# A change to a kernel

A Trainium2 kernel in raw Bass. Each change is traced through the code before it is run; then its result is given, and at the end why.

## The inputs

From the reference program:

~~~python
D_MODEL = 2048
BATCH = 1
SEQ = 256
DEPTH = 2
CHUNK = 64
EPS = 1e-6
D_MIX = D_MODEL
D_LRU = D_MIX // 2
LRU_BLOCKS = 16
LRU_BLOCK = D_LRU // LRU_BLOCKS
CONV_WIDTH = 4
LRU_C = 8.0
HEAD_DIM = 64
N_Q_HEADS = (D_MIX - D_LRU) // HEAD_DIM
N_KV_HEADS = 2
Q_PER_KV = N_Q_HEADS // N_KV_HEADS
Q_DIM = N_Q_HEADS * HEAD_DIM
KV_DIM = N_KV_HEADS * HEAD_DIM
IN_COLS = 2 * D_LRU + Q_DIM + 2 * KV_DIM
WINDOW = 128
WINDOW_CHUNKS = WINDOW // CHUNK
S5_GROUP = 16
S5_GROUPS = D_MODEL // S5_GROUP
S5_STATE = 64
D_FF = 4 * D_MODEL
N_EVEN = (DEPTH + 1) // 2
N_ODD = DEPTH // 2
NEG_INF = -1e30
kernel_name = "hybrid_rglru_swa_sink_s5_trunk"
~~~

The reference program's inputs, by name, type and shape:

~~~text
x: float32 [1, 256, 2048]
mix_norm_e: float32 [1, 2048]
w_in_e: float32 [1, 2048, 3328]
conv_w: float32 [1, 4, 1024]
conv_b: float32 [1, 1024]
lru_wa: float32 [1, 16, 64, 64]
lru_ba: float32 [1, 1024]
lru_wx: float32 [1, 16, 64, 64]
lru_bx: float32 [1, 1024]
lru_lambda: float32 [1, 1024]
q_gain: float32 [1, 64]
k_gain: float32 [1, 64]
sinks: float32 [1, 16]
w_out_e: float32 [1, 2048, 2048]
mix_norm_o: float32 [1, 2048]
s5_lam_re: float32 [1, 128, 64]
s5_lam_im: float32 [1, 128, 64]
s5_log_step: float32 [1, 128]
s5_b_re: float32 [1, 128, 64, 16]
s5_b_im: float32 [1, 128, 64, 16]
s5_c_re: float32 [1, 128, 16, 64]
s5_c_im: float32 [1, 128, 16, 64]
s5_d: float32 [1, 2048]
w_glu: float32 [1, 2048, 4096]
ffn_norm: float32 [2, 2048]
w_up: float32 [2, 2048, 8192]
w_down: float32 [2, 8192, 2048]
~~~

## The kernel

This version passes the check below. Parts that the changes do not touch are left out, as marked.

~~~python
from contextlib import ExitStack, contextmanager
import math
import concourse.bass as bass
from concourse import mybir
F32 = mybir.dt.float32
F32R = mybir.dt.float32r
ACT = mybir.ActivationFunctionType
ALU = mybir.AluOpType
AX = mybir.AxisListType
P = 128
D = 2048
L = 256
KC = D // P
EPS = 1e-6
DL = D // 2
LC = DL // P
NKV = 2
NH = 2 * LC + NKV
HD = 64
# ... lines 20 to 25 left out
UK = 4
NU = KC // UK
TW = 2 * P
# ... lines 29 to 44 left out
P_GT = P_XB + 4
P_OUT = P_GT + 4
# ... lines 47 to 51 left out
GATE0 = ATT0 + 2 * LC
G_MIX0, G_MIX1, G_FF0, G_FF1, C_D, C_CW, C_CB = 0, 16, 32, 48, 64, 80, 112
# ... lines 54 to 57 left out
class Tally:
    def __init__(self, sem, value=0):
        self.sem, self.start, self.count, self.seen = sem, value, 0, 0
# ... lines 61 to 66 left out
    def inc(self, ins):
        ins.then_inc(self.sem, 1)
        self.skip(1)
    def wait(self, eng, n=1):
        self.skip(n)
        eng.wait_ge(self.sem, self.value)
# ... lines 73 to 86 left out
def trunk_kernel(nc, x, mix_norm_e, w_in_e, conv_w, conv_b, lru_wa, lru_ba, lru_wx, lru_bx, lru_lambda,
                 q_gain, k_gain, sinks, w_out_e, mix_norm_o, s5_lam_re, s5_lam_im, s5_log_step,
                 s5_b_re, s5_b_im, s5_c_re, s5_c_im, s5_d, w_glu, ffn_norm, w_up, w_down, out):
    w_in, w_out, w_gl = w_in_e[0], w_out_e[0], w_glu[0]
    ctx = ExitStack()
    with ctx:
        def sb(name, shape, dt=F32, on=ctx):
            return on.enter_context(nc.sbuf_tensor(name, shape, dt))
        def sem(name):
            return ctx.enter_context(nc.semaphore(name))
# ... lines 97 to 103 left out
        with ExitStack() as o:
            xc = sb("xc", [P, LC, L], on=o)
            lr = sb("lr", [P, LC, L], on=o)
# ... lines 107 to 111 left out
        A2 = sb("A2", [P, KC, 2 * L], F32R)
        raw = sb("raw", [P, NU, UK, TW])
        Wh = sb("Wh", [P, NU, UK, TW], F32R)
        Wl = sb("Wl", [P, NU, UK, TW], F32R)
# ... lines 116 to 137 left out
        with ExitStack() as o:
            lt = sb("lt", [P, LC, L], on=o)
        qT = sb("qT", [P, LC, L])
        kvT = sb("kvT", [P, 2, L])
        with ExitStack() as o:
            li = sb("li", [P, LC, L], on=o)
        xb = sb("xb", [P, LC, L + 3])
        gT = sb("gT", [P, LC, L])
# ... lines 146 to 153 left out
        cross = sb("cross", [P, 2, 2, L])
# ... lines 155 to 176 left out
        ls = sb("ls", [P, 6, LC])
        am = sb("am", [P, 2, 6, NCH])
        ps = ctx.enter_context(nc.psum_tensor("ps", [P, 4, 512], F32))
        px = ctx.enter_context(nc.psum_tensor("px", [P, 4, 512], F32))
# ... lines 181 to 189 left out
        landed = [sem(f"landed{s}") for s in range(NU)]
# ... lines 191 to 202 left out
        lo_split = sem("lo_split")
        unit_done = sem("unit_done")
        crossed = sem("crossed")
        pair_read = sem("pair_read")
        hid_ready = sem("hid_ready")
        op_hi = sem("op_hi")
        a1_ready = sem("a1_ready")
        a2_ready = sem("a2_ready")
# ... lines 211 to 221 left out
        s5_exp = sem("s5_exp")
        s5_arg = sem("s5_arg")
        s5_small = sem("s5_small")
        lru_sp = sem("lru_sp")
        xb_ready = sem("xb_ready")
        g_ready = sem("g_ready")
# ... lines 228 to 233 stand in the diff
        lru_h = sem("lru_h")
        lru_y = sem("lru_y")
        qk_sq = sem("qk_sq")
        qk_sum = sem("qk_sum")
        qk_var = sem("qk_var")
        qk_root = sem("qk_root")
# ... lines 240 to 250 left out
        p_copied = sem("p_copied")
# ... lines 252 to 285 left out
        def steps_of(c):
            return slice(TPC * c, TPC * c + TPC)
        def win_bank():
            return px[:, 0, :]
        def ct_bank():
            return px[:, 2, 0:2 * HD].rearrange("p (k n) -> p k n", k=2)
        def k_bank():
            return px[:, 1, 0:HD].rearrange("p (t h) -> p t h", t=TPC)
        def v_bank():
            return px[:, 0, :].rearrange("p (t k n) -> p t k n", t=TPC, k=2)
        def y_bank():
            return px[:, 2, 0:L].rearrange("p (t n) -> p t n", t=TPC)
        def rho_bank():
            return px[:, 1, :].rearrange("p (t k n) -> p t k n", t=TPC, k=2)
        def g_bank():
            return px[:, 3, :].rearrange("p (t k n) -> p t k n", t=TPC, k=2)
        def glu_unit(u):
            s, h = divmod(u, 2)
            return s, (P_GLU + h) % 2
        def cos_of(c):
            return slot[:, c % NSLOT, S_COS:S_SIN].rearrange("p (t n) -> p t n", t=TPC).unsqueeze(2)\
                .to_broadcast([P, TPC, 2, NC4])
# ... lines 308 to 313 stand in the diff
            return px[:, half // 2, (half % 2) * L:(half % 2) * L + L]
        def out_before(j):
            return {6: range(5), 7: range(5, 6), 8: range(6, 8)}[j]
        def sum_bank(n):
            return px[:, 0 if n == 3 else 3, 0:L]
        def prepared_at(c):
# ... lines 320 to 322 left out
        def double_pairs(eng, n_pairs, body, *per_pair, first=0, last=0):
            for j in range(first):
                body(j, j % 2)
            mid = (n_pairs - first - last) // 2
            if mid:
                with trips(eng, mid, *per_pair) as i:
                    body(i * 2 + first, 0)
                    body(i * 2 + (first + 1), 1)
            for j in range(n_pairs - last, n_pairs):
                body(j, j % 2)
        @block.sync
        def _(sp):
            def load_pair(g, wide, row0, col0, turn=0):
                for s in range(NU):
                    if not (isinstance(g, int) and g == 0):
                        sp.wait_ge(lo_split, (g - 1) * NU + (s + 1))
                    src = wide[bass.ds(row0 + (s + turn) % NU * UK * P, UK * P), bass.ds(col0, TW)]
                    sp.dma_start(raw[:, s], src.rearrange("(c p) n -> p c n", p=P)).then_inc(landed[s], 16)
            def load_mlp(g0, layer, quarters=QTR):
                with sp.Fori(0, quarters) as q:
                    with sp.Fori(0, 8) as j:
                        load_pair(q * 16 + j + g0, w_up[layer], 0, q * D + j * TW)
                    with sp.Fori(0, 8) as j:
                        load_pair(q * 16 + j + (g0 + 8), w_down[layer], q * D, j * TW)
            def load_x(b):
                sp.dma_start(xin[:, :, bass.ts(b, 512)], x[0].rearrange("(a p) d -> p a d", p=P)[:, :, bass.ts(b, 512)])\
                    .then_inc(x_loaded[b], 16)
            def load_first(u):
                s, h = divmod(u, 2)
                if u >= NU:
                    sp.wait_ge(lo_split, u - NU + 1)
                src = w_in[s * UK * P:(s + 1) * UK * P, QKV0 + h * TW:QKV0 + (h + 1) * TW]
                sp.dma_start(raw[:, u % NU], src.rearrange("(c p) n -> p c n", p=P)).then_inc(landed[u % NU], 16)
# ... lines 356 to 363 left out
            for u in range(NU, 2 * NU):
                load_first(u)
            load_pair(P_Q + 2, w_in, 0, 2 * TW + QKV0)
            sp.wait_ge(zeroed, 1)
            for k, w in enumerate((lru_wa, lru_wx)):
                for h in range(2):
                    half = slice(64 * h, 64 * h + 64)
                    sp.dma_start(wax[half, k, :, half],
                                  w[0].rearrange("(c h) i j -> h i c j", h=2)[h]).then_inc(wax_loaded, 16)
# ... lines 373 to 380 stand in the diff
                load_pair(j + g, w_up[0], 0, j * TW + (QTR - 1) * D)
            for j in range(2):
                load_pair(g + 8 + j, w_down[0], (QTR - 1) * D, j * TW)
            sp.wait_ge(unit_done, (g + 8) * NU)
            def load_slot(c):
                if c >= NSLOT:
                    sp.wait_ge(s5_y, c - NSLOT + 1)
                sp.dma_start(slot[:, c % NSLOT, :], par_d[c]).then_inc(slot_loaded[c % NSLOT], 16)
            sp.wait_ge(kd_stored, 16)
            for j in range(2, 8):
                load_pair(g + 8 + j, w_down[0], (QTR - 1) * D, j * TW)
                if j - 2 < NSLOT:
                    load_slot(j - 2)
            def load_glu(u):
                s, h = divmod(u, 2)
                sp.wait_ge(lo_split, P_GLU * NU + u - NU + 1)
                src = w_gl[s * UK * P:(s + 1) * UK * P, h * D:h * D + TW]
                sp.dma_start(raw[:, u % NU], src.rearrange("(c p) n -> p c n", p=P)).then_inc(landed[u % NU], 16)
            def load_third(s):
                sp.wait_ge(lo_split, (P_GLU + 1) * NU + s + 1)
                src = w_gl[s * UK * P:(s + 1) * UK * P, TW:2 * TW]
                sp.dma_start(raw[:, s], src.rearrange("(c p) n -> p c n", p=P)).then_inc(landed[s], 16)
            for u in range(2 * NU):
                load_glu(u)
            for c in range(KC):
                sp.wait_ge(s5_ge, c + 1)
                sp.dma_start(y_d[c].rearrange("(t q) (j n) -> (q j) t n", t=TPC, j=CT), yb[:, c % 2])\
# ... lines 408 to 410 left out
                sp.wait_ge(y_stored[c % 2], 16 * (c // 2 + 1))
                if c >= 3:
                    sp.wait_ge(a2_ready, 48 + c - 2)
                sp.dma_start(yt[:, c % 3, :], y_d[c]).then_inc(y_loaded[c % 3], 16)
                if c in (12, 14):
                    load_third((c - 12) // 2)
            for s in range(2, NU):
                load_third(s)
            load_pair(P_GLU + 3, w_gl, 0, TW + D)
            with sp.Fori(2, 8) as j:
                for h in range(2):
                    load_pair(j * 2 + (h + P_GLU), w_gl, 0, j * TW + h * D)
            load_mlp(P_MLP1, 1)
            with sp.Fori(0, KC // 2) as i:
                sp.wait_ge(out_c, i + 1)
# ... lines 426 to 428 left out
            sp.wait_ge(out_stored, 16 * (KC // 2))
        @block.tensor
        def _(pe):
            mm = nc.tensor.matmul
            pe.wait_ge(consts, 1)
            pe.wait_ge(gain_loaded, 16)
            nc.tensor.transpose(px[:, 3, 0:KC], prow[0:KC, :], ident[0:KC, 0:KC]).then_inc(gain_t, 1)
# ... lines 436 to 445 left out
            def first_unit(u):
                s, h = divmod(u, 2)
                pe.wait_ge(lo_split, u + 1)
                pe.wait_ge(a1_ready, 2 * (s + 1))
                for t in range(2):
                    for c in range(UK):
                        k = s * UK + c
                        cols = slice(t * P, t * P + P)
                        wide = lambda: mm(ps[:, 2 * h + t, :], Wh[:, u % NU, c, cols], A1[:, k, :],
                                          start=(k == 0), stop=(k == KC - 1))
                        half = lambda: mm(ps[:, 2 * h + t, 0:L], Wl[:, u % NU, c, cols], A1[:, k, 0:L],
# ... lines 457 to 463 left out
                last.then_inc(unit_done, 1)
            def pair(g, d, A, ready=None, base=0, per_unit=0, turn=0, beside=None):
                b = 2 * d
                if not (isinstance(g, int) and g < 2):
                    pe.wait_ge(pair_read, g - 1)
                for s in range(NU):
                    pe.wait_ge(lo_split, g * NU + (s + 1))
                    if ready is not None:
                        pe.wait_ge(ready, base + per_unit * (s + 1))
                    for t in range(2):
                        for c in range(UK):
                            n = s * UK + c
                            k = (n + turn * UK) % KC
                            cols = slice(t * P, t * P + P)
                            wide = lambda: mm(ps[:, b + t, :], Wh[:, s, c, cols], A[:, k, :],
                                              start=(n == 0), stop=(n == KC - 1))
                            half = lambda: mm(ps[:, b + t, 0:L], Wl[:, s, c, cols], A[:, k, 0:L],
                                              start=False, stop=False)
                            if n == KC - 1:
                                half()
                                last = wide()
                            else:
                                wide()
                                last = half()
                    last.then_inc(unit_done, 1)
                    if beside:
                        beside(s)
            def channel_sum(n):
                pe.wait_ge(squared, 8 * n)
                mm(sum_bank(n), ones[:, :], ss[:, 0], start=True, stop=False)
                mm(sum_bank(n), ones[:, :], ss[:, 1], start=False, stop=True).then_inc(rms_sum, 1)
# ... lines 495 to 552 left out
            def scores(i):
# ... lines 554 to 558 left out
                for n in range(NCH):
                    for h in range(2):
                        half = slice(64 * h, 64 * h + 64)
# ... lines 562 to 566 left out
            def transpose_probs(i):
                pe.wait_ge(probs, i + 1)
                if i >= 1:
                    pe.wait_ge(p_copied, i)
# ... lines 571 to 574 left out
            def weigh_values(i):
                pe.wait_ge(p_copied, i + 1)
                if i >= 1:
                    pe.wait_ge(a2_ready, i)
                for n in range(NCH):
                    for h in range(2):
                        nk = P if n else CH
                        last = mm(px[64 * h:64 * h + 64, 3, n * CH:n * CH + CH],
# ... lines 583 to 585 left out
            def gates(c):
# ... lines 587 to 590 left out
                if c >= 2:
                    pe.wait_ge(gates_sg, c - 1)
                for k in range(2):
                    last = mm(px[:, c % 2, k * L:k * L + L], wax[:, k, c, :], xc[:, c, :], start=True, stop=True)
                last.then_inc(gates_mm, 1)
            def beside(n):
# ... lines 597 to 611 left out
                if not odd and 0 <= i < LC:
                    scores(i)
                if not odd and 0 <= i - 2 < LC:
                    transpose_probs(i - 2)
                if odd and 0 <= i - 2 < LC:
                    weigh_values(i - 2)
                if 0 <= n - GATE0 < LC:
# ... lines 619 to 626 stand in the diff
                if c >= 1:
                    pe.wait_ge(ct_ready, c)
                for k in range(2):
                    for g in range(2):
                        last = mm(ct_bank()[64 * g:64 * g + 64, k, :], craw[:, k, c, :], identg[:, g], start=True, stop=True)
                last.then_inc(ct_mm, 1)
            def s5_b_rows(c):
# ... lines 634 to 636 left out
                for t in range(TPC):
                    for k in range(2):
                        for g in range(2):
                            own = slice(64 * g, 64 * g + 64)
                            n = (2 * t + k) * HD
                            last = mm(win_bank()[own, n:n + HD], bp[own, c % 2, k, t].rearrange("p h j -> p (h j)"),
                                      ident[own, own], start=True, stop=True)
                last.then_inc(win_mm, 1)
            def s5_kernels(c):
# ... lines 646 to 648 left out
                for t in range(TPC):
                    for k in range(2):
                        for g in range(2):
                            own = slice(64 * g, 64 * g + 64)
                            last = mm(k_bank()[own, t, :], bp[own, c % 2, k, t].rearrange("p h j -> p (h j)"),
# ... lines 654 to 662 left out
            def mlp(g0, a1_at, a1_unit, a2_at, norm, last_hook=None, hook=None):
                def up(j, d, q=0, quarter0=True):
                    pair(q * 16 + j + g0, (g0 + d) % 2, A1, a1_ready, a1_at, a1_unit)
# ... lines 666 to 721 left out
            def glu_piece(n):
                u, t = divmod(n, 2)
                s, d = glu_unit(u)
                if n == 0:
                    pe.wait_ge(pair_read, P_GLU)
                if t == 0:
                    pe.wait_ge(lo_split, P_GLU * NU + u + 1)
                    pe.wait_ge(a2_ready, 48 + UK * (s + 1))
                for c in range(UK):
                    k = s * UK + c
                    cols = slice(t * P, t * P + P)
                    wide = lambda: mm(ps[:, 2 * d + t, :], Wh[:, u % NU, c, cols], A2[:, k, :],
                                      start=(k == 0), stop=(k == KC - 1))
                    half = lambda: mm(ps[:, 2 * d + t, 0:L], Wl[:, u % NU, c, cols], A2[:, k, 0:L],
# ... lines 736 to 742 left out
                if t == 1:
                    last.then_inc(unit_done, 1)
# ... lines 745 to 754 left out
            for n in range(9, 4 * NU):
                glu_piece(n)
            phase(P_GLU + 2, 14, A2)
            def frames_major(i):
# ... lines 759 to 761 left out
                for a in range(2):
                    for c in range(2):
                        last = nc.tensor.transpose(px[:, i % 2, (2 * a + c) * P:(2 * a + c + 1) * P],
# ... lines 765 to 772 left out
        def _(act):
            fn = nc.scalar.activation
            act.dma_start(prow[0:KC, :], mix_norm_e[0].rearrange("(c p) -> c p", p=P)).then_inc(gain_loaded, 16)
            hi = Tally(op_hi)
            xf = Tally(x_final)
            hid = Tally(hid_ready)
            var = Tally(rms_var)
            root = Tally(rms_root)
            gate = Tally(gated)
            act.preload_act_table(ACT.Copy)
            def split(g, s):
                act.wait_ge(landed[s], (g + 1) * 16)
# ... lines 785 to 792 stand in the diff
                        split(g + 1, s)
                        if beside:
                            beside(s)
                if before:
                    before()
                act.wait_ge(unit_done, (g + 1) * NU)
                cross_terms(d)
            def rms():
                act.preload_act_table(ACT.Sqrt)
                var.wait(act)
                root.inc(fn(rs[:, :], nv[:, :], ACT.Sqrt))
            def operand_from_x(j, col):
                xf.wait(act)
                for c in range(2):
                    last = fn(A1[:, bass.ds(j * 2 + c, 1), 0:L], xT[:, bass.ds(j * 2 + c, 1), :], ACT.Copy,
                              scale=gain(j * 2 + (col + c)))
                hi.inc(last)
            act.wait_ge(gain_ready, 1)
            for i in range(KC // 2):
                act.wait_ge(xt_done, i + 1)
                src = px[:, i % 3, :].rearrange("p (c t) -> p c t", c=2)
                fn(xT[:, 2 * i:2 * i + 2, :], src, ACT.Copy).then_inc(x_copied, 1)
                for c in range(2):
                    last = fn(A1[:, 2 * i + c, 0:L], src[:, c], ACT.Copy, scale=gain(G_MIX0 + 2 * i + c))
                hi.inc(last)
                if i % 2 == 1:
                    for u in (i - 1, i):
                        split(u // NU, u % NU)
            for a in range(2):
                if a:
                    act.wait_ge(x_squares, a)
                fn(la.rearrange("p c t -> p (c t)"), xin[:, a, :], ACT.Square, accum_out=xsq[:, a:a + 1]).then_inc(x_squares, 1)
            split(2, 0)
            split(2, 1)
            act.wait_ge(unit_done, 2 * NU - 1)
            cross_terms(0)
            split(2, 2)
            act.wait_ge(unit_done, 2 * NU)
            cross_terms(1)
            split(2, 3)
            rms()
            act.wait_ge(par_ready, 1)
            fn(s5w[:, 0, :], scol[:, 0:NT], ACT.Exp).then_inc(s5_exp, 1)
            pair(2, 0)
            act.wait_ge(s5_arg, 2)
            fn(s5w[:, 7, :], s5w[:, 1, :], ACT.Exp)
            fn(s5w[:, 8, :], s5w[:, 6, :], ACT.Tanh, scale=0.5)
            fn(ls[:, 1, :], ls[:, 0, :], ACT.Exp, scale=-1.0)
            fn(s5w[:, 4, :], s5w[:, 4, :], ACT.Sin)
            fn(s5w[:, 5, :], s5w[:, 5, :], ACT.Sin).then_inc(s5_exp, 1)
            pair(3, 1)
            pair(4, 0)
            def softmax_exp(i):
# ... lines 846 to 849 left out
                for n in range(NCH):
                    nk = P if n else CH
                    fn(pb[:, d, n, 0:nk], px[:, d, n * P:n * P + nk], ACT.Exp, bias=am[:, d, 1, n:n + 1],
                       scale=HD ** -0.5, accum_out=am[:, d, 2, n:n + 1])
                fn(am[:, d, 3, :], am[:, d, 1, :], ACT.Exp, bias=scol[:, NT + i:NT + i + 1]).then_inc(expd, 1)
            def copy_probs(i):
                d = i % 2
                act.wait_ge(p_t, i + 1)
                fn(pt[0:64, d, 0, :], px[0:64, 2, 0:P], ACT.Copy)
                fn(pt[:, d, 1:NCH, :], px[:, 2, P:NCH * P].rearrange("p (n q) -> p n q", n=NCH - 1), ACT.Copy)\
                    .then_inc(p_copied, 1)
            def attended(i):
                if i == 0:
# ... lines 863 to 868 stand in the diff
                fn(li[:, c], px[:, c % 2, L:2 * L], ACT.Sigmoid, bias=pcol2[:, C_BX + c:C_BX + c + 1])\
                    .then_inc(gates_sg, 1)
            def beside(n):
                if n == SLOT_ROOT:
                    act.wait_ge(qk_var, 1)
                    fn(root18[:, :], nv[0:NH, :], ACT.Sqrt).then_inc(qk_root, 1)
# ... lines 875 to 877 left out
                    act.dma_start(kd[0:64, 1, :], kvT[64:P, 0, :]).then_inc(kd_loaded, 16)
                i, odd = divmod(n - ATT0, 2)
                if odd and 0 <= i < LC:
                    softmax_exp(i)
                if not odd and 0 <= i - 2 < LC:
                    copy_probs(i - 2)
# ... lines 884 to 913 stand in the diff
                    fn(xin.rearrange("p a (i d) -> p a i d", i=8)[:, :, i, :],
                       px[:, i % 2, :].rearrange("p (a d) -> p a d", a=2), ACT.Copy).then_inc(out_c, 1)
            def mlp(g0, final, hook=None, last_hook=None):
                def up(j, d, q=0, quarter0=True, beside=None):
                    pair(q * 16 + j + g0, (g0 + d) % 2, beside=beside,
                         before=rms if quarter0 and isinstance(j, int) and j == 0 else None)
                    hid.wait(act)
                    c = (g0 + d) % 2
                    hi.inc(fn(A2[:, bass.ds(j * 2, 2), 0:L], cross[:, c], ACT.Copy))
                def down(j, d, q=0, nxt=True, beside=None):
                    pair(q * 16 + j + (g0 + 8), (g0 + d) % 2, nxt=nxt, beside=beside)
# ... lines 925 to 930 left out
                else:
                    double_pairs(act, 8, up, (hi, 2), (hid, 2), first=2)
                    double_pairs(act, 8, down)
                    with trips(act, QTR - 2, (hi, 8), (hid, 8)) as q:
                        double_pairs(act, 8, lambda j, d: up(j, d, q + 1, False), (hi, 2), (hid, 2))
                        double_pairs(act, 8, lambda j, d: down(j, d, q + 1))
                double_pairs(act, 8, lambda j, d: up(j, d, QTR - 1, False), (hi, 2), (hid, 2))
                xf.skip(8 * (QTR - 1))
# ... lines 939 to 942 left out
                else:
# ... lines 944 to 947 left out
                    double_pairs(act, 8, last_down, last=2)
                    store_frames(8)
            def s5_c_columns(c):
# ... lines 951 to 954 left out
                fn(ct[:, c % 2, 0].rearrange("p t h -> p (t h)"), ct_bank()[:, 0], ACT.Copy)
                fn(ct[:, c % 2, 1].rearrange("p t h -> p (t h)"), ct_bank()[:, 1], ACT.Copy, scale=-1.0)\
                    .then_inc(ct_ready, 1)
            def s5_b_rows(c):
# ... lines 959 to 961 left out
                fn(stg[:, c % 2, S_IN:S_OUT], win_bank(), ACT.Copy).then_inc(win_ready, 1)
# ... lines 963 to 967 left out
            def scaled_input(j, s):
                if j >= 1 and s == 2:
                    i, b = j - 1, (j - 1) % 2
                    xf.wait(act)
# ... lines 972 to 975 left out
                    for k in range(2):
                        last = fn(uc[:, b, k], xT[:, 2 * i + k, :].rearrange("p (n j) -> p j n", j=CT), ACT.Copy,
                                  scale=gain(G_MIX1 + 2 * i + k))
# ... lines 979 to 991 left out
            def s5_gelu(c):
# ... lines 993 to 995 left out
                fn(yb[:, c % 2], y_bank(), ACT.Gelu_apprx_tanh).then_inc(s5_ge, 1)
            def s5_high(c):
                act.wait_ge(y_loaded[c % 3], 16 * (c // 3 + 1))
                fn(A2[:, c, 0:L], yt[:, c % 3, :], ACT.Copy).then_inc(s5_hi, 1)
# ... lines 1000 to 1015 left out
            def glu_gate(j, c):
                act.wait_ge(pair_read, j + (P_GLU + 1))
                gate.inc(fn(cross[:, c], cross[:, c], ACT.Sigmoid))
                xf.wait(act)
                for k in range(2):
                    last = fn(A1[:, bass.ds(j + (k - 1), 1), 0:L], xT[:, bass.ds(j + (k - 1), 1), :], ACT.Copy,
                              scale=gain(j + (G_FF1 + k - 1)))
# ... lines 1023 to 1030 left out
            act.wait_ge(unit_done, (P_GLU + 2) * NU - 1)
            cross_terms(P_GLU % 2)
            split(P_GLU + 2, 2)
            act.wait_ge(unit_done, (P_GLU + 2) * NU)
# ... lines 1035 to 1042 left out
        def _(dve):
            tt, ts, stt = nc.vector.tensor_tensor, nc.vector.tensor_scalar, nc.vector.scalar_tensor_tensor
            seq = Tally(dve_seq)
            hi = Tally(op_hi)
# ... lines 1047 to 1049 left out
            def link(ins):
                seq.inc(ins)
                seq.again(dve)
            def split(g, s):
                dve.wait_ge(hi_split, g * NU + (s + 1))
                tt(Wl[:, s], raw[:, s], Wh[:, s].bitcast(F32), ALU.subtract).then_inc(lo_split, 1)
            def parameters():
# ... lines 1057 to 1066 left out
                link(ts(ls[:, 1, :], pcol2[:, C_LAM:C_LAM + LC], -1.0, None, ALU.mult))
                tt(ls[:, 0, :], ls[:, 1, :], pcol2[:, C_LAM:C_LAM + LC], ALU.max).then_inc(s5_arg, 1)
            dve.wait_ge(gain_t, 1)
            nc.vector.tensor_copy(pcol[:, 0:KC], px[:, 3, 0:KC]).then_inc(gain_ready, 1)
            dve.wait_ge(gain_ready, 1)
            for i in range(KC // 2):
                hi.wait(dve)
                dve.wait_ge(x_copied, i + 1)
                src = px[:, i % 3, :].rearrange("p (c t) -> p c t", c=2)
                for c in range(2):
                    k = 2 * i + c
                    last = stt(A1[:, k, L:2 * L], src[:, c], gain(G_MIX0 + k), A1[:, k, 0:L].bitcast(F32),
                               ALU.mult, ALU.subtract)
                last.then_inc(a1_ready, 1)
                if i % 2 == 1:
                    for u in (i - 1, i):
                        split(u // NU, u % NU)
            def inv_root(v, r, w, done=None):
# ... lines 1085 to 1088 left out
                if done is None:
# ... lines 1090 to 1092 left out
            def rms():
                sums.wait(dve)
                ts(nv[:, :], sum_bank(sums.value), 1.0 / D, EPS, ALU.mult, ALU.add).then_inc(rms_var, 1)
                root.wait(dve)
                inv_root(nv[:, :], rs[:, :], nw[:, :])
            rs2 = rs[:, :].unsqueeze(1).to_broadcast([P, 2, L])
            def pair(g, d, nxt=True, before=None, beside=None, dest=None):
                if nxt:
                    for s in range(NU):
                        split(g + 1, s)
                        if beside:
                            beside(s)
# ... lines 1105 to 1114 stand in the diff
                link(tt(dest, cross[:, d], rs2, ALU.mult))
            def residual(j, d):
                xs = xT[:, bass.ds(j * 2, 2), :]
                tt(xs, xs, cross[:, d], ALU.add).then_inc(x_final, 1)
            def operand_from_x(j, col):
                hi.wait(dve)
                for c in range(2):
                    k = bass.ds(j + c, 1)
                    last = stt(A1[:, k, L:2 * L], xT[:, k, :], gain(j + (col + c)), A1[:, k, 0:L].bitcast(F32),
                               ALU.mult, ALU.subtract)
                last.then_inc(a1_ready, 1)
# ... lines 1126 to 1130 left out
            S = [ls[:, k, :] for k in range(6)]
            def s5_arguments(part):
                if part == 0:
# ... lines 1134 to 1138 left out
                    for out_, turn in ((s2, 0.0), (c2, 0.25)):
                        link(ts(tmp, hb, TWO_PI_INV, turn, ALU.mult, ALU.add))
# ... lines 1141 to 1145 left out
                        link(ts(out_, out_, 2.0 * math.pi * turn, None, ALU.add))
# ... lines 1147 to 1150 left out
            def softplus(part):
# ... lines 1152 to 1160 left out
                if part == 1:
# ... lines 1162 to 1165 left out
                    ts(S[5], S[4], -1.0, None, ALU.mult).then_inc(lru_sp, 1)
# ... lines 1167 to 1215 left out
            def head_squares(j):
                if j >= 2:
                    dve.wait_ge(qk_sum, j - 1)
                for c in range(2 if j < 4 else 1):
                    src = qT[:, 2 * j + c] if j < 4 else kvT[:, 0]
# ... lines 1221 to 1223 left out
            for half in range(2):
                ts(sq[:, half, 0:P], ident[:, :], xsq[:, half:half + 1], None, ALU.mult).then_inc(squared, 4)
# ... lines 1226 to 1258 left out
            def attended(i):
                hi.wait(dve)
                tt(A2[:, LC + i, L:2 * L], px[:, 3, 0:L], A2[:, LC + i, 0:L].bitcast(F32), ALU.subtract)\
                    .then_inc(a2_ready, 1)
            def normed(i, half):
                return stt(qT[:, i], qT[:, i], pcol2[:, C_QG:C_QG + 1], wide_root(half), ALU.mult, ALU.mult)
            def beside(n):
# ... lines 1266 to 1269 left out
                if n == SLOT_SUM:
                    dve.wait_ge(qk_sum, 5)
                    ts(nv[0:NH, :], px[0:NH, 3, L:2 * L], 1.0 / HD, EPS, ALU.mult, ALU.add).then_inc(qk_var, 1)
                    dve.wait_ge(v_t, 1)
                    nc.vector.tensor_copy(vw[:, :, :], px[:, 2, 0:3 * P].rearrange("p (w n) -> p w n", w=3))\
# ... lines 1275 to 1293 left out
                    dve.wait_ge(qk_wide, 2)
                    normed(LC - 1, 7).then_inc(q_normed, 1)
                i, odd = divmod(n - ATT0, 2)
                if not odd and 0 <= i < LC:
                    softmax_max(i)
                if odd and 0 <= i - 1 < LC:
# ... lines 1300 to 1309 stand in the diff
                        dve.wait_ge(lru_a, c + 4)
                        link(tt(la[:, h], lr[:, h], lr[:, h], ALU.mult))
                        stt(lt[:, h], la[:, h], 1.0, lt[:, h], ALU.add, ALU.mult).then_inc(lru_m2, 1)
            for g in range(P_XB, P_OUT):
                j = g - P_XB
# ... lines 1315 to 1339 stand in the diff
                    pair(q * 16 + j + g0, c, beside=beside,
                         before=rms if quarter0 and isinstance(j, int) and j == 0 else None)
                    link(tt(cross[:, c], cross[:, c], rs2, ALU.mult))
                    stt(cross[:, c], cross[:, c], 0.0, cross[:, c], ALU.max, ALU.mult).then_inc(hid_ready, 1)
                    hi.wait(dve)
                    k = bass.ds(j * 2, 2)
                    tt(A2[:, k, L:2 * L], cross[:, c], A2[:, k, 0:L].bitcast(F32), ALU.subtract).then_inc(a2_ready, 1)
                def down(j, d, q=0, nxt=True, beside=None):
                    c = (g0 + d) % 2
                    pair(q * 16 + j + (g0 + 8), c, nxt=nxt, beside=beside)
                    residual(j, c)
# ... lines 1351 to 1356 left out
                else:
                    double_pairs(dve, 8, up, (hi, 2), (seq, 2), first=2)
                    double_pairs(dve, 8, down)
                    with trips(dve, QTR - 2, (hi, 8), (seq, 8)) as q:
                        double_pairs(dve, 8, lambda j, d: up(j, d, q + 1, False), (hi, 2), (seq, 2))
                        double_pairs(dve, 8, lambda j, d: down(j, d, q + 1))
                double_pairs(dve, 8, lambda j, d: up(j, d, QTR - 1, False), (hi, 2), (seq, 2))
                double_pairs(dve, 8, lambda j, d: down(j, d, QTR - 1,
# ... lines 1365 to 1409 left out
            def glu_gate(j, c):
                gate.wait(dve)
                link(tt(cross[:, c], cross[:, c], cross[:, 1 - c], ALU.mult))
                xs = xT[:, bass.ds(j - 1, 2), :].rearrange("p c (n i) -> p c i n", i=CT)
                tt(xs, xs, cross[:, c].rearrange("p c (i n) -> p c i n", i=CT), ALU.add).then_inc(x_final, 1)
# ... lines 1415 to 1432 left out
        def _(pool):
            tt = nc.gpsimd.tensor_tensor
            seq = Tally(pool_seq)
            xf = Tally(x_final)
            def link(ins):
                seq.inc(ins)
                seq.again(pool)
# ... lines 1440 to 1447 left out
            def rows(col, src, n):
                pool.dma_start(prow[col:col + n, :], src.rearrange("(c p) -> c p", p=P)).then_inc(par_loaded, 16)
            def rows2(col, src, n):
                pool.dma_start(prow2[col:col + n, :], src.rearrange("(c p) -> c p", p=P)).then_inc(par_loaded, 16)
# ... lines 1452 to 1461 left out
            for col, src in ((C_QG, q_gain), (C_KG, k_gain)):
                for h in range(2):
                    pool.dma_start(prow2[col:col + 1, h * HD:h * HD + HD], src).then_inc(par_loaded, 16)
# ... lines 1465 to 1474 left out
            def add_squares(xs):
                sqd.again(pool)
                link(tt(sq[:, :, :], xs, xs, ALU.mult))
                sqd.inc(tt(ss[:, :, :], ss[:, :, :], sq[:, :, :], ALU.add))
# ... lines 1479 to 1482 left out
            for j in range(4):
                c = slice(2 * j, 2 * j + 2)
# ... lines 1485 to 1487 left out
                link(tt(xc[:, c], xb[:, c, 0:L], column(C_CW), ALU.mult))
                for k in range(1, 4):
                    link(tt(sq[:, :, :], xb[:, c, k:k + L], column(C_CW + k * LC), ALU.mult))
                    link(tt(xc[:, c], xc[:, c], sq[:, :, :], ALU.add))
                tt(xc[:, c], xc[:, c], column(C_CB), ALU.add).then_inc(conv_done, 1)
            def norm_squares(count, skip):
                pool.wait_ge(rms_sum, count - 1)
                xf.skip(skip)
                zero_squares()
# ... lines 1497 to 1502 stand in the diff
                pool.dma_start(braw[:, k], s5_b[0].rearrange("(j g) p h -> (g p) j h", g=2)).then_inc(bc_loaded, 16)
            for k, s5_c in enumerate((s5_c_re, s5_c_im)):
                pool.dma_start(craw[:, k], s5_c[0].rearrange("g h p -> (g h) p").rearrange("(c p) n -> p c n", p=P))\
                    .then_inc(bc_loaded, 16)
            pool.wait_ge(d_zero, 1)
            pool.dma_start(dcol[CT - 1::CT, :], s5_d[0].rearrange("(t q) -> q t", q=2 * SH), allow_slow_non_contiguous=True)\
# ... lines 1509 to 1511 left out
            def product(out_re, out_im, a, b):
# ... lines 1513 to 1517 left out
                link(tt(out_re, shape(0), shape(1), ALU.subtract))
# ... lines 1519 to 1550 left out
            def turns(c):
# ... lines 1552 to 1555 left out
                half = t4.rearrange("p w t h j -> p w (t h j)")
# ... lines 1557 to 1572 left out
            def c_powers(c):
# ... lines 1574 to 1582 left out
                tt(to[:, :, 1], t4[:, 2], t4[:, 3], ALU.subtract).then_inc(wout_ready, 1)
# ... lines 1584 to 1619 left out
            for i in range(KC // 2):
                xf.wait(pool)
# ... lines 1622 to 1631 left out
            def s5_turned(c):
# ... lines 1633 to 1635 left out
                tt(zb[:, c % 2], ab[:, c % 2, 0], ab[:, c % 2, 1, :, ::-1, :], ALU.subtract).then_inc(s5_z, 1)
            def s5_low(c):
                pool.wait_ge(s5_hi, c + 1)
                tt(A2[:, c, L:2 * L], yt[:, c % 3, :], A2[:, c, 0:L].bitcast(F32), ALU.subtract).then_inc(a2_ready, 1)
# ... lines 1640 to 1673 left out
~~~

## The check

Each version is built for the chip and then run in the instruction-level simulator with its race detector on. The run must end, and the outputs must be finite and agree with the reference within bounds. A version can fail by a data race, a semaphore race, a deadlock, NaN or inf, wrong values, a read of memory that it has not written, or a refusal by the build. The simulator fills memory that was never written with NaN and refuses most reads of bytes that still belong to an earlier tile.

## Change 1, to the kernel above

~~~diff
--- before.py
+++ after.py
@@ -228,6 +228,7 @@
         conv_done = sem("conv_done")
         gates_mm = sem("gates_mm")
         gates_sg = sem("gates_sg")
+        lru_u = sem("lru_u")
         lru_a = sem("lru_a")
         lru_m2 = sem("lru_m2")
         lru_m = sem("lru_m")
@@ -308,6 +309,11 @@
         def sin_of(c):
             return slot[:, c % NSLOT, S_SIN:S_ALL].rearrange("p (t k n) -> p t k n", t=TPC, k=2)
         root18 = pb[0:NH, 0].rearrange("p n q -> p (n q)")[:, 0:L]
+        def out_unit(u):
+            return (u // 2, 2 + u % 2) if u < 8 else (u % 4, (u - 8) // 4)
+        def out_banks(p):
+            b = 2 * ((P_OUT + p) % 2)
+            return ps[:, b:b + 2, :] if p < 2 else px[:, 2 * (p - 2):2 * (p - 2) + 2, :]
         def squares_of(j, c):
             return pt[:, j % 2].rearrange("p n q -> p (n q)")[:, c * L:c * L + L]
         def wide_root(half):
@@ -373,8 +379,13 @@
                 load_pair(P_Q + 3 + k, w_in, 0, (3 + k) * TW + QKV0)
             with sp.Fori(0, 8) as j:
                 load_pair(j + P_XB, w_in, 0, j * TW)
-            for j in range(8):
-                load_pair(P_OUT + j, w_out, 0, j * TW, turn=2)
+            for u in range(4 * NU):
+                p, s = out_unit(u)
+                sp.wait_ge(lo_split, P_OUT * NU + u - NU + 1)
+                src = w_out[s * UK * P:(s + 1) * UK * P, p * TW:(p + 1) * TW]
+                sp.dma_start(raw[:, u % NU], src.rearrange("(c p) n -> p c n", p=P)).then_inc(landed[u % NU], 16)
+            for j in range(4, 8):
+                load_pair(P_OUT + j, w_out, 0, j * TW)
             load_mlp(P_MLP0, 0, QTR - 1)
             g = P_MLP0 + 16 * (QTR - 1)
             with sp.Fori(0, 8) as j:
@@ -619,8 +630,34 @@
                     gates(n - GATE0)
             for g in range(P_XB, P_OUT):
                 pair(g, g % 2, A1, beside=lambda s: beside((g - P_XB) * NU + s))
-            pair(P_OUT, P_OUT % 2, A2, turn=2, ready=a2_ready, base=0, per_unit=4)
-            double_pairs(pe, 7, lambda j, d: pair(j + (P_OUT + 1), (P_OUT + 1 + d) % 2, A2, turn=2), last=1)
+            for u in range(4 * NU):
+                p, s = out_unit(u)
+                if u == 0:
+                    pe.wait_ge(pair_read, P_OUT - 1)
+                if u == 2:
+                    pe.wait_ge(pair_read, P_OUT)
+                if u == 4:
+                    pe.wait_ge(gates_sg, LC)
+                if u == 6:
+                    pe.wait_ge(p_copied, LC)
+                pe.wait_ge(lo_split, P_OUT * NU + u + 1)
+                pe.wait_ge(a2_ready, {2: 4, 3: 8, 0: 12, 1: 16}[s])
+                for t in range(2):
+                    for c in range(UK):
+                        k = s * UK + c
+                        cols = slice(t * P, t * P + P)
+                        start, stop = (s, c) == (2, 0), (s, c) == (1, UK - 1)
+                        wide = lambda: mm(out_banks(p)[:, t, :], Wh[:, u % NU, c, cols], A2[:, k, :], start=start, stop=stop)
+                        half = lambda: mm(out_banks(p)[:, t, 0:L], Wl[:, u % NU, c, cols], A2[:, k, 0:L],
+                                          start=False, stop=False)
+                        if stop:
+                            half()
+                            last = wide()
+                        else:
+                            wide()
+                            last = half()
+                last.then_inc(unit_done, 1)
+            double_pairs(pe, 4, lambda j, d: pair(j + (P_OUT + 4), (P_OUT + d) % 2, A2))
             def s5_c_columns(c):
                 if c == 0:
                     pe.wait_ge(bc_loaded, 64)
@@ -785,8 +822,9 @@
                 if not (isinstance(g, int) and g == 0):
                     act.wait_ge(unit_done, (g - 1) * NU + (s + 1))
                 fn(Wh[:, s], raw[:, s], ACT.Copy).then_inc(hi_split, 1)
-            def cross_terms(d):
-                fn(cross[:, d], ps[:, 2 * d:2 * d + 2, L:2 * L], ACT.Copy).then_inc(crossed, 1)
+            def cross_terms(d, banks=None):
+                banks = ps[:, 2 * d:2 * d + 2, :] if banks is None else banks
+                fn(cross[:, d], banks[:, :, L:2 * L], ACT.Copy).then_inc(crossed, 1)
             def pair(g, d, nxt=True, before=None, beside=None):
                 if nxt:
                     for s in range(NU):
@@ -863,6 +901,9 @@
                     act.wait_ge(s5_small, 1)
                 act.wait_ge(att_o, i + 1)
                 hi.inc(fn(A2[:, LC + i, 0:L], px[:, 3, 0:L], ACT.Copy))
+            def gate_tanh(c):
+                act.wait_ge(gates_sg, c + 1)
+                fn(lt[:, c], lr[:, c], ACT.Tanh, scale=ls[:, 4, c:c + 1])
             def gates(c):
                 act.wait_ge(gates_mm, c + 1)
                 fn(lr[:, c], px[:, c % 2, 0:L], ACT.Sigmoid, bias=pcol2[:, C_BA + c:C_BA + c + 1])
@@ -884,30 +925,51 @@
                 if odd and 0 <= i - 2 < LC:
                     attended(i - 2)
                 if 0 <= n - GATE0 < LC:
+                    if n == GATE0:
+                        act.wait_ge(lru_sp, 1)
+                    else:
+                        gate_tanh(n - GATE0 - 1)
                     gates(n - GATE0)
                 if n == GATE0 + LC:
-                    act.wait_ge(gates_sg, LC)
-                    act.wait_ge(lru_sp, 1)
-                    for c in range(LC):
-                        fn(lt[:, c], lr[:, c], ACT.Tanh, scale=ls[:, 4, c:c + 1])
-                if n == GATE0 + LC + 1:
+                    gate_tanh(LC - 1)
                     for c in range(LC):
                         fn(lr[:, c], lr[:, c], ACT.Exp, scale=ls[:, 5, c:c + 1]).then_inc(lru_a, 1)
             for g in range(P_XB, P_OUT):
                 pair(g, g % 2, beside=lambda s: beside((g - P_XB) * NU + s))
-            for c in range(0, LC, 4):
-                act.wait_ge(lru_m2, c // 4 + 1)
-                fn(lt[:, c:c + 4], lt[:, c:c + 4], ACT.Sqrt).then_inc(lru_m, 1)
+            def out_split(u):
+                split(P_OUT + u // NU, u % NU)
+            def decay_root(h):
+                act.wait_ge(lru_m2, h + 1)
+                fn(lt[:, 4 * h:4 * h + 4], lt[:, 4 * h:4 * h + 4], ACT.Sqrt).then_inc(lru_m, 1)
+            def lru_high(h):
+                act.wait_ge(lru_u, LC)
+                for c in range(4 * h, 4 * h + 4):
+                    act.wait_ge(lru_y, c + 1)
+                    hi.inc(fn(A2[:, c, 0:L], gT[:, c], ACT.Copy))
+            out_split(4)
+            decay_root(0)
+            out_split(5)
+            decay_root(1)
+            out_split(6)
             act.wait_ge(g_ready, 4)
             for c in range(0, LC, 4):
                 fn(gT[:, c:c + 4], gT[:, c:c + 4], ACT.Gelu_apprx_tanh).then_inc(lru_h, 1)
-            for c in range(LC):
-                act.wait_ge(lru_y, c + 1)
-                hi.inc(fn(A2[:, c, 0:L], gT[:, c], ACT.Copy))
+            out_split(7)
+            lru_high(0)
+            out_split(8)
+            out_split(9)
+            lru_high(1)
+            for u in range(10, 16):
+                out_split(u)
+            for p in range(4):
+                out_split(16 + p)
+                act.wait_ge(unit_done, P_OUT * NU + 13 + p)
+                cross_terms((P_OUT + p) % 2, out_banks(p))
+                operand_from_x(p, G_FF0)
             def out_pair(j, d):
-                pair(j + P_OUT, (P_OUT + d) % 2)
-                operand_from_x(j, G_FF0)
-            double_pairs(act, 8, out_pair, (hi, 2), (xf, 2))
+                pair(j + (P_OUT + 4), (P_OUT + d) % 2)
+                operand_from_x(j + 4, G_FF0)
+            double_pairs(act, 4, out_pair, (hi, 2), (xf, 2))
             def store_frames(j):
                 for i in out_before(j):
                     act.wait_ge(out_t, i + 1)
@@ -1105,10 +1167,10 @@
                 if before:
                     before()
                 evict(g, d, dest)
-            def evict(g, d, dest=None):
+            def evict(g, d, dest=None, banks=None):
                 dve.wait_ge(crossed, g + 1)
-                tt(cross[:, d] if dest is None else dest, ps[:, 2 * d:2 * d + 2, 0:L], cross[:, d], ALU.add)\
-                    .then_inc(pair_read, 1)
+                banks = ps[:, 2 * d:2 * d + 2, :] if banks is None else banks
+                tt(cross[:, d] if dest is None else dest, banks[:, :, 0:L], cross[:, d], ALU.add).then_inc(pair_read, 1)
                 dve.wait_ge(pair_read, g + 1)
             def projection(g, d, dest, **kw):
                 pair(g, d, **kw)
@@ -1300,10 +1362,6 @@
                     softmax_norm(i - 1)
                 if odd and 0 <= i - 2 < LC:
                     attended(i - 2)
-                if n == GATE0 + LC:
-                    dve.wait_ge(gates_sg, LC)
-                    for c in range(0, LC, 4):
-                        tt(li[:, c:c + 4], li[:, c:c + 4], xc[:, c:c + 4], ALU.mult)
                 if n == GATE0 + LC + 1:
                     for c in range(0, LC, 4):
                         h = slice(c, c + 4)
@@ -1315,25 +1373,53 @@
                 dest = xb[:, 2 * j:2 * j + 2, 3:3 + L] if j < 4 else gT[:, 2 * j - 8:2 * j - 6, :]
                 pair(g, g % 2, beside=lambda s: beside(j * NU + s))
                 tt(dest, cross[:, g % 2], rs2, ALU.mult).then_inc(xb_ready if j < 4 else g_ready, 1)
-            for c in range(0, LC, 4):
-                h = slice(c, c + 4)
-                dve.wait_ge(lru_m, c // 4 + 1)
-                link(tt(li[:, h], li[:, h], lt[:, h], ALU.mult))
-                for k in range(c, c + 4):
+            def out_split(u):
+                split(P_OUT + u // NU, u % NU)
+            def lru_input(h):
+                c = slice(4 * h, 4 * h + 4)
+                dve.wait_ge(lru_m, h + 1)
+                dve.wait_ge(lru_u, 4 * h + 4)
+                link(tt(li[:, c], li[:, c], lt[:, c], ALU.mult))
+            def lru_scan(h):
+                for k in range(4 * h, 4 * h + 4):
                     last = nc.vector.tensor_tensor_scan(la[:, k], lr[:, k], li[:, k], 0.0, ALU.mult, ALU.add)
                 link(last)
-                dve.wait_ge(lru_h, c // 4 + 1)
-                for k in range(c, c + 4):
+            def lru_gated(h):
+                dve.wait_ge(lru_h, h + 1)
+                for k in range(4 * h, 4 * h + 4):
                     tt(gT[:, k], gT[:, k], la[:, k], ALU.mult).then_inc(lru_y, 1)
-            for c in range(LC):
-                hi.wait(dve)
-                tt(A2[:, c, L:2 * L], gT[:, c], A2[:, c, 0:L].bitcast(F32), ALU.subtract).then_inc(a2_ready, 1)
+            def lru_low(h):
+                for c in range(4 * h, 4 * h + 4):
+                    hi.wait(dve)
+                    tt(A2[:, c, L:2 * L], gT[:, c], A2[:, c, 0:L].bitcast(F32), ALU.subtract).then_inc(a2_ready, 1)
+            out_split(4)
+            out_split(5)
+            lru_input(0)
+            lru_scan(0)
+            out_split(6)
+            lru_gated(0)
+            lru_input(1)
+            out_split(7)
+            lru_low(0)
+            lru_scan(1)
+            out_split(8)
+            lru_gated(1)
+            out_split(9)
+            lru_low(1)
+            for u in range(10, 16):
+                out_split(u)
+            for p in range(4):
+                out_split(16 + p)
+                c = (P_OUT + p) % 2
+                evict(P_OUT + p, c, banks=out_banks(p))
+                residual(p, c)
+                operand_from_x(p * 2, G_FF0)
             def out_pair(j, d):
                 c = (P_OUT + d) % 2
-                pair(j + P_OUT, c)
-                residual(j, c)
-                operand_from_x(j * 2, G_FF0)
-            double_pairs(dve, 8, out_pair, (hi, 2))
+                pair(j + (P_OUT + 4), c)
+                residual(j + 4, c)
+                operand_from_x(j * 2 + 8, G_FF0)
+            double_pairs(dve, 4, out_pair, (hi, 2))
             def mlp(g0, final, hook=None):
                 def up(j, d, q=0, quarter0=True, beside=None):
                     c = (g0 + d) % 2
@@ -1497,6 +1583,9 @@
                 with trips(pool, KC // 2, (xf, 1), (seq, 1), (sqd, 1)) as i:
                     xf.wait(pool)
                     add_squares(xT[:, bass.ds(i * 2, 2), :])
+            for c in range(LC):
+                pool.wait_ge(gates_sg, c + 1)
+                tt(li[:, c], li[:, c], xc[:, c], ALU.mult).then_inc(lru_u, 1)
             pool.wait_ge(a2_ready, KC)
             nc.gpsimd.memset(dcol[:, :], 0.0).then_inc(d_zero, 1)
             for k, s5_b in enumerate((s5_b_re, s5_b_im)):
~~~

### Trace

1. Hunks in order.
- `lru_u`: a new semaphore.
- `out_unit`, `out_banks`: order of 16 weight units for output pairs p=0..3. Banks are ps for p<2, px 0-1 for p=2, px 2-3 for p=3.
- sync: `w_out` loads per unit into `raw[:, u % NU]`, then pairs 4..7 with no turn.
- PE: 16 units, then four ordinary pairs.
- ACT: `cross_terms` takes banks. `gate_tanh` moves up to slots GATE0+1 onward. Exp moves to GATE0+LC. LRU steps interleave with `out_split`.
- DVE: `evict` takes banks. The `li*xc` product is removed. LRU is split into halves.
- Pool: `li*xc` per channel, incrementing `lru_u`, before the wait on `a2_ready`.

2. Unit order. u=0..7 gives (0,2),(0,3),(1,2),(1,3),(2,2),(2,3),(3,2),(3,3); u=8..11 gives p=0..3 with s=0; u=12..15 gives p=0..3 with s=1. Every (p,s) occurs once. `start` is true at (2,0), the first matmul of p in each bank t. `stop` is true at (1,3), the last. Each p owns two banks, so no `first_mm` meets another open group; the Trainium skill (PSUM) makes the zero region one 2 KiB bank. The sums are complete.

3. Ring of `raw`, `Wh`, `Wl`. Sync waits for `lo_split` at P_OUT*4+u-3. For u=0 that is unit 0 of pair P_OUT-1, the previous user of slot 0; for u=15 it is unit 11. `landed[u%4]` rises 16 per unit, and `split(P_OUT+u//4, u%4)` waits (g+1)*16, so the numbers agree. ACT's split of u waits `unit_done` P_OUT*4+u-3, so unit u-4 has been multiplied before `Wh` is rewritten; DVE follows through `hi_split`. Units 0..3 are split by pair P_OUT-1 (`nxt`), 4..15 explicitly, 16..19 by `out_split(16 + p)`, which are pair P_OUT+4's. The later `out_pair` starts at g=P_OUT+4 and splits P_OUT+5 onward. No unit is split twice or missed.

4. PSUM ownership before the first write. u=0 waits `pair_read` P_OUT-1, so pair P_OUT-2 with the same ps banks is evicted; u=2 waits P_OUT for the other half. u=4 takes px 0-1, last used by `gates`, and waits `gates_sg` LC, the second of ACT's two reads in FIFO order. u=6 takes px 2-3. Bank 2 is released by `p_copied` LC. Is bank 3, holding the attention outputs, released? ACT's read precedes `op_hi`, DVE's read increments `a2_ready`, and u=1 (s=3) has already waited for 8, so all eight reads are over. Closed by `{2: 4, 3: 8, 0: 12, 1: 16}[s]`.

5. PSUM release. ACT reads p after `unit_done` P_OUT*4+13+p, which is unit 12+p, the last of p. DVE evicts after `crossed` P_OUT+p+1. PE then works in other banks. Pair P_OUT+4 waits `pair_read` P_OUT+3, covering p=0; P_OUT+5 waits P_OUT+4, covering p=3. Hence any later use of px by the S5 or norm code on PE comes after those evictions.

6. Is `cross[:, c]` overwritten while a residual still reads it? For p=2 ACT has passed `operand_from_x(0)`, which waits for `x_final` of residual 0; p=3 and later pairs are alike. For p=0 and 1, the previous readers are the `rs2` products incrementing `g_ready`; ACT waited `g_ready` 4. Closed.

7. `gate_tanh` writes `lt` earlier, and `lt` sits at qT's address, since the block `o` closes and `qT` of the same size follows. The last reader of `qT` is `scores(7)`, at slot ATT0+14 = GATE0-2. `gates(0)` on PE at GATE0 is later, and matmuls complete in program order (the Trainium skill, TensorE). ACT's `gates(0)` waits `gates_mm` 1, and `gate_tanh(0)` comes one slot later. The DVE writes of `qT` precede `scores` through `q_normed` and, for the later heads, through `maxed` and `expd`. No overlap remains.

8. `gate_tanh(c)` reads `lr[:, c]` after `gates_sg` c+1, the increment of the sigmoid after the one that wrote `lr`. Exp now follows in slot GATE0+LC; `gate_tanh(7)` waited `gates_sg` 8, so every `lr` is written. Exp overwrites `lr` after the Tanh read, which for channels 0 to 6 the wait for `gates_sg` 8 covers. DVE's `lru_a` wait at GATE0+9 also covers `lt`.

9. Can the earlier `lru_sp` wait at GATE0 hang? DVE reaches slot n after ACT's split at n, which precedes ACT's `beside(n)`. A hang would need `softplus(1)` in a DVE slot after GATE0. The calls are left out; the printed tail of DVE's `beside`, from ATT0 onward, contains none. The inputs come from `s5_arg` and `s5_exp`, made around pairs 2 and 3. Nothing printed shows a cycle.

10. `li`. ACT increments `gates_sg` after writing `li[:, c]`; Pool waits c+1, multiplies in place, and increments `lru_u`. `xc` was written by Pool itself, and PE's gate matmul read of `xc` precedes that `gates_sg`. The wait on `gates_sg` also covers Pool's own writes of `xc`, since PE's gate matmul waited for `conv_done`. DVE waits `lru_u` 4h+4 before using `li`. Does Pool arrive? The code sits after the conv loop and outside `norm_squares`, so only conversions already needed by the gates precede it.
`li` also lies over `xb`. The ACT writes of `li` are where they were, and Pool's write goes to the same bytes after its own conv reads. That closes too.

11. Is `xc` or `lr` possibly under A2? Both are in a closed block before `A2`, though the intervening allocations are left out. If they coincide, A2[0:4] covers `xc` and A2[4:8] covers `lr`. `lru_high(0)` waits `lru_u` LC, so Pool has finished with `xc`. Half 1 waits `lru_y` 5..8, after `lru_scan(1)`, so `lr` is free. `lru_low` follows via `hi`. The alias is safe either way.

12. ACT/DVE cycle. ACT: s4, root0, s5, root1, s6, gelu, s7, high0, s8, s9, high1, s10... DVE: s4, s5, input0, scan0, s6, gated0, input1, s7, low0, scan1, s8, gated1, s9, low1, s10... root0 and root1 need `lru_m2`, made before. gated0 needs gelu, which ACT does after s6. high0 needs gated0, which needs DVE's s6, given by ACT's s6. low0 needs high0. ACT's s8 needs PE unit 4, free of LRU data. high1 needs gated1, preceded by DVE's s8. low1 follows. Unit 8 needs `a2_ready` 12 from low0, and ACT first waits for unit 8 at s12; unit 12 needs 16. Acyclic.

13. Same-engine dependences on DVE: `lru_input` and `lru_scan` end in `link`, so the scan sees the product and `lru_gated` sees `la`. `lru_low` reads `gT` behind `hi`, which ACT raises after `lru_y`. Root reads of `lt` on ACT follow `lru_m2`.

14. Loop tails. `double_pairs(..., 4)` makes two trips, j=0..3. Pair j+P_OUT+4 has bank (P_OUT+d)%2, the right parity. `operand_from_x(j+4)` on ACT addresses chunk 2j+8, DVE uses `j*2+8`, and residual j+4 the same. Counts are 4+4 in `x_final`, `op_hi` and `a1_ready`, the old eight. A1's last PE reads were in pair P_OUT-1, finished.

15. Forecast: no fault follows from the printed lines. The riskiest new access is the out-projection into px banks 2-3, closed by `pe.wait_ge(p_copied, LC)` together with the earlier `a2_ready` 8. The early write of `lt` over `qT` comes next, closed by `gates_mm`. The residual doubt is the unprinted position of softplus. A pass is expected.

Verdict before the run: it passes the check (chance of passing: 86 in 100).

### Result

The version passed the check. It also gave the right result on a Trainium2 chip.

## Why change 1 passed

A near version failed with a data race:

~~~text
RaceCondition: Single-core race (core 0)
WRITE(A2) without proper synchronization with prior op READ(xc) which is Pool instruction #71, but this WRITE is only synchronized with Pool instructions through #70.
Prior Instruction I-15327 :  PL TensorTensor wait:S[gates_sg]>=5 out=[dt.float32@li_set+1024:[[2048, 128], [1, 256]]] in=[dt.float32@li_set+1024:[[2048, 128], [1, 256]], dt.float32@xc_set+1024:[[2048, 128], [1, 256]]] op=AluOpType.mult  update:S[lru_u]++1
Current Instruction I-10202 : ACT Activation wait:S[lru_y]>=3 out=[dt.float32r@A2_set+1024:[[8192, 128], [1, 256]]] in=[dt.float32@gT_set+512:[[2048, 128], [1, 256]], 0, 1, 0] func=ActivationFunctionType.Copy  update:S[op_hi]++1
~~~

From that version to this one:

~~~diff
--- before.py
+++ after.py
@@ -943,4 +943,5 @@
                 fn(lt[:, 4 * h:4 * h + 4], lt[:, 4 * h:4 * h + 4], ACT.Sqrt).then_inc(lru_m, 1)
             def lru_high(h):
+                act.wait_ge(lru_u, LC)
                 for c in range(4 * h, 4 * h + 4):
                     act.wait_ge(lru_y, c + 1)
~~~

The easiest place to break is `lru_high(0)`. It writes A2 chunks 0 to 3, and the near run's message shows that those bytes still belong to `xc`, allocated in a block closed before `A2`. Both accesses in the message start at offset 1024. An A2 chunk is 512 elements, so that is chunk 2. An `xc` channel is 256 elements, so that is channel 4.

The product `li*xc` now runs on Pool, channel by channel. `lru_y` alone orders the ACT write only behind the Pool work that DVE waited for: `lru_input(0)` waits `dve.wait_ge(lru_u, 4 * h + 4)`, which is 4, the products of channels 0 to 3. The message agrees: the write with `wait:S[lru_y]>=3` (c=2) is ordered with Pool through #70, while #71, with `wait:S[gates_sg]>=5`, still reads `xc` channel 4.

The only line that differs, `act.wait_ge(lru_u, LC)`, waits for all eight products before any write of the first half. The DVE low halves follow through `op_hi`. The rule comes from the code and the message: bytes reused across engines need a wait covering their last reader. The passing version also gave the right result on a chip; the near version on a chip is not run.

The trace in hindsight. The forecast was right. Step 11 decided it: it suspected A2 over `xc` and closed it with `lru_u` LC. The message confirms the `xc` half of that alias. For `lr`, the wait on `lru_y` 5 to 8 holds either way.

Recounting agrees: `lo_split` P_OUT*4+u-3, `unit_done` P_OUT*4+13+p, four pairs in two trips, `scores(7)` at GATE0-2.

Step 15 ranked px banks 2-3 as the riskiest access; the near run points to step 11's place instead. Step 9 rested on the unprinted place of `softplus`; the pass settles that no hang occurs there. Step 10's arrival of Pool passed over left-out lines.

To carry over. When a product moves to another engine, per channel, check each later write into reused bytes against the last read of the old tensor by address: the wait on the data being written may cover only some of the channels that lie under it.
